# A change to a kernel

A Trainium2 kernel in raw Bass. Each change is traced through the code before it is run; then its result is given, and at the end why.

## The inputs

From the reference program:

~~~python
D_MODEL = 1024
BATCH = 1
SEQ = 256
DEPTH = 2
GRID_W = 64
CTX_LEN = 256
F_GROUPS = 4
F_GROUP_DIM = D_MODEL // 8
F_WIDTH = F_GROUPS * F_GROUP_DIM
HEAD_DIM = 64
N_HEADS = (D_MODEL // 2) // HEAD_DIM
N_KV_HEADS = N_HEADS // 4
GQ = N_HEADS // N_KV_HEADS
Q_WIDTH = N_HEADS * HEAD_DIM
KV_WIDTH = N_KV_HEADS * HEAD_DIM
KV_START = F_WIDTH + Q_WIDTH
MIX_IN = F_WIDTH + Q_WIDTH + 2 * KV_WIDTH
MIX_OUT = F_WIDTH + Q_WIDTH
Q_BLOCK = 128
ROPE_THETA = 10000.0
AXIS_ROT_DIM = HEAD_DIM // 2
ATTN_SCALE = HEAD_DIM ** -0.5
D_INNER = 2 * D_MODEL
SSM_HEAD_DIM = 64
N_SSM_HEADS = D_INNER // SSM_HEAD_DIM
N_GROUPS = 4
HEADS_PER_GROUP = N_SSM_HEADS // N_GROUPS
D_STATE = 128
D_CONV = 5
CONV_PAD = D_CONV // 2
CONV_DIM = D_INNER + 2 * N_GROUPS * D_STATE
SSM_IN = D_INNER + CONV_DIM + 2 * N_SSM_HEADS
CHUNK = 128
DT_MIN = 0.001
DT_MAX = 0.1
A_MIN = 1.0
A_MAX = 16.0
D_FF = 2816
N_EXPERTS = 8
TOP_K = 2
D_FF_EXPERT = 3584
N_EVEN = (DEPTH + 1) // 2
N_ODD = DEPTH // 2
~~~

The reference program's inputs, by name, type and shape:

~~~text
x: float32 [1, 256, 1024]
c: float32 [1, 1024]
ctx: float32 [1, 256, 1024]
c_ctx: float32 [1024]
ada_w: float32 [2, 1024, 6144]
ada_b: float32 [2, 6144]
norm_w: float32 [2, 4, 1024]
mix_in_w: float32 [1, 1024, 1280]
q_norm_w: float32 [1, 64]
k_norm_w: float32 [1, 64]
mix_out_w: float32 [1, 1024, 1024]
ffn_gu_w: float32 [1, 1024, 5632]
ffn_down_w: float32 [1, 2816, 1024]
ssm_in_w: float32 [1, 1024, 5184]
ssm_conv_w: float32 [1, 5, 3072]
ssm_conv_b: float32 [1, 3072]
ssm_dt_bias: float32 [1, 2, 32]
ssm_a_log: float32 [1, 2, 32]
ssm_d: float32 [1, 32]
ssm_norm_w: float32 [1, 2048]
ssm_out_w: float32 [1, 2048, 1024]
router_w: float32 [1, 1024, 8]
moe_gu_w: float32 [1, 8, 1024, 7168]
moe_down_w: float32 [1, 8, 3584, 1024]
~~~

## The kernel

This version passes the check below. Parts that the changes do not touch are left out, as marked.

~~~python
from contextlib import ExitStack
import numpy as np
import concourse.bass as bass
from concourse import mybir
P = 128
D_MODEL = 1024
SEQ = 256
CTX_LEN = 256
GRID_W = 64
F_GROUPS = 4
F_GROUP_DIM = D_MODEL // 8
F_WIDTH = F_GROUPS * F_GROUP_DIM
# ... lines 13 to 20 left out
N_GROUPS = 4
# ... lines 22 to 24 left out
CONV_DIM = D_INNER + 2 * N_GROUPS * D_STATE
# ... lines 26 to 30 left out
KC = D_MODEL // P
LAT, CTX = (0, 1), (2, 3)
NBLK = 4
# ... lines 34 to 44 left out
U_MIXIN = MIX_IN // UCOL
# ... lines 46 to 60 left out
S_SSMOUT = S_GRP + N_GROUPS * GROUP_UNITS - 2
# ... lines 62 to 64 left out
N_CONST = 784
# ... lines 66 to 112 left out
def build(nc, A, out):
    es = ExitStack()
    with es:
# ... lines 116 to 119 left out
        bank = [es.enter_context(nc.psum_tensor(f"bank{i}", [P, 512], F32)) for i in range(8)]
# ... lines 121 to 128 left out
        con = sb("con", [P, N_CONST])
        cols = sb("cols", [P, N_COLS])
        ada = sb("ada", [P, 2, 48, 2])
# ... lines 132 to 144 left out
        ident = con[:, C_ID:C_ID + P]
        ones = con[:, C_ONE:C_ONE + P]
        tri = [con[:, C_TF:C_TF + P], con[:, C_TB:C_TB + P]]
        strict = con[:, C_ST:C_ST + P]
        iota = con[:, C_IO:C_IO + P]
        iota8 = con[:, C_I8:C_I8 + 8]
        sel = con[:, C_SEL:C_SEL + 8]
# ... lines 152 to 164 left out
        xn = [m0.take(D_MODEL) for _ in range(2)]
# ... lines 166 to 176 left out
        t1s = [m1.take(512) for _ in range(2)]
        prob = [m1.take(512) for _ in range(2)] + t1s
        pts = [m1.take(512) for _ in range(2)]
# ... lines 180 to 198 left out
        grow = [m5.take(D_MODEL) for _ in range(4)]
        sg = [m5.take(512) for _ in range(2)]
# ... lines 201 to 203 left out
        asum = [m5.take(ACOL) for _ in range(2)]
# ... lines 205 to 226 left out
        xtok = [v3(s0.take(4 * 512), 4) for _ in range(2)]
        cbm = [a.take(512).rearrange("p (d b n) -> p d b n", d=2, b=2) for a in (s0, sx)]
        cpad = [s0.take(2 * 260).rearrange("p (s n) -> p s n", s=2) for _ in range(2)]
        cacc = [s0.take(512) for _ in range(2)]
# ... lines 231 to 239 left out
        mt = [s0.take(512) for _ in range(2)]
        dtr = mt[0][0:64, :]
        ce = [s0.take(512) for _ in range(2)]
# ... lines 243 to 247 left out
        mgrow = [o0.take(D_MODEL) for _ in range(2)]
# ... lines 249 to 254 left out
        mhb = [o0.take(MCOL) for _ in range(2)]
# ... lines 256 to 260 left out
        rw = v3(o0.take(64), 8)
        rwa = v3(o0.take(64), 8)
        lgc = o0.take(8)
# ... lines 264 to 272 left out
        gd, ge, gs, g1, g2 = (o0.take(2) for _ in range(5))
# ... lines 274 to 279 left out
        first_cap, row_of, pick = (v3(o0.take(16), 2) for _ in range(3))
        w1, w2, r1, r2 = (o0.take(2) for _ in range(4))
# ... lines 282 to 292 left out
        ld_x, ld_ctx, ld_con, ld_first, ld_vec, ld_qkw, ld_ssm, ld_rw = (
            sem(n) for n in ("ld_x", "ld_ctx", "ld_con", "ld_first", "ld_vec", "ld_qkw", "ld_ssm", "ld_rw"))
# ... lines 295 to 297 left out
        n_ss, n_rms, n_rstd, xn_ready, xt_done, xmod_done, xsplit_hi, xsplit_done = (
            sem(n) for n in ("n_ss", "n_rms", "n_rstd", "xn_ready", "xt_done", "xmod_done", "xsplit_hi", "xsplit_done"))
        lin_evac = sem("lin_evac")
# ... lines 301 to 305 left out
        grow_t, grow_ready = sem("grow_t"), sem("grow_ready")
# ... lines 307 to 314 left out
        pr_copy, cv_v, cv_acc, cv_out, tr_t, tr_copy, cb_t, cb_m = (
            sem(n) for n in ("pr_copy", "cv_v", "cv_acc", "cv_out", "tr_t", "tr_copy", "cb_t", "cb_m"))
# ... lines 317 to 320 left out
        gy_v, gy_done, gq_done, gn_t, gn_copy, gn_rms, gn_rstd, gf_v, gf_hi, gf_done = (
            sem(n) for n in ("gy_v", "gy_done", "gq_done", "gn_t", "gn_copy", "gn_rms", "gn_rstd", "gf_v", "gf_hi", "gf_done"))
# ... lines 323 to 325 left out
        rw_scaled, lg_const, rt_cnt = (sem(n) for n in ("rw_scaled", "lg_const", "rt_cnt"))
        so_half, o_sq, o_ev, ph_t, x_half = (sem(n) for n in ("so_half", "o_sq", "o_ev", "ph_t", "x_half"))
# ... lines 328 to 373 left out
        def norms(n):
            return n + 2
# ... lines 376 to 380 left out
            return GROWS.index(POSTS[n][:2])
        def post_src(n):
            b = POSTS[n][2]
            return y[:, b, :] if n < 8 else yout[:, b, :]
        def xn_of(n):
            return xn[n % 2]
        def t32_of(n):
            return (t32, t32b)[n % 2]
        def mixin_bank(u, b):
            return bank[4 * ((u + 1) % 2) + b]
        def mod_cols(m, s):
            l, w = m // 2, m % 2
            return moda[:, m, :, s], ada[:, l, 24 * w:24 * w + KC, s]
        AT_SCALE = HEAD_DIM ** -0.5
        ITERS = [("dft", i) for i in range(8)] + [("att", i) for i in range(32)]
        def at_info(i):
            s, b, h = i // 16, i // 8, i % 8
            return s, b, h, (0, 4) if s == 0 else (2, 2)
# ... lines 399 to 404 stand in the diff
        def sum_sides(a):
            return (0, 1) if a - N_ADA // 2 < ADA_FIRST else (0,)
        def pair_of(j):
            return ITERS[2 * j:2 * j + 2] if 0 <= j < N_PAIRS else []
        NQ = 8
        NST, NEV = 6, 4
        ST_BLOCKS = ((2, 3, 0), (3, 2, 1))
        CONV_X, CONV_B, CONV_C = range(4), 4, 5
        def unit_heads(g, q):
            d, hp = divmod(q, 4)
            return d, hp, d * N_SSM_HEADS + g * HPG + 2 * hp
        def state_of(d, b):
            return hst[d][b if d == 0 else 1 - b]
        ssd_order = []
        for g in range(N_GROUPS + 1):
            if g < N_GROUPS:
                ssd_order += [("x", g, 0), ("x", g, 1), ("bc", g, 0)]
            if g >= 2:
# ... lines 423 to 428 left out
        def used_by(g, k):
# ... lines 430 to 434 left out
            if g < N_GROUPS - 1:
                return a + k
            return a + min(k, 4) + max(0, k - 6)
        LIN_MIXOUT = U_MIXIN * NBLK
        LIN_SSMOUT = LIN_MIXOUT + 2 * NBLK
# ... lines 440 to 467 left out
        def _(sp):
            owner = {}
            def free(u):
                if slot(u) in owner:
                    kind, n = owner[slot(u)]
                    if kind == "ada":
# ... lines 474 to 480 left out
            def load_ada(a0, a1):
                for a in range(a0, a1):
# ... lines 483 to 485 left out
                    load(u, "ada", a, raw_ada(a), wcols(A["ada_w"][l], c * ACOL, ACOL))
                    owner[slot(u + 1)] = ("ada", a)
# ... lines 488 to 510 left out
            def load_sum(j, h):
                if sum_unit(j) is None:
                    return
                l, c = divmod(sum_unit(j), N_ADA // 2)
                if j == 1:
                    sp.wait_ge(xsplit_done, norms(8))
# ... lines 517 to 532 left out
            x0, b0, c0 = D_INNER, 2 * D_INNER, 2 * D_INNER + N_GROUPS * D_STATE
# ... lines 534 to 537 left out
            for n, (kind, g, i) in enumerate(ssd_order):
# ... lines 539 to 545 left out
                if n == 2:
                    sp.wait_ge(xsplit_done, norms(N_SSM + 4))
# ... lines 548 to 551 left out
            for i in range(2 * U_MIXOUT):
                kq, half = SSM_OUT[i]
                if i == RAW:
                    sp.wait_ge(yy_t, N_GROUPS * NQ)
                if i == RAW + 1:
                    sp.wait_ge(gn_t, N_GROUPS)
# ... lines 558 to 561 left out
            sp.dma_start(rw, A["router_w"][0].rearrange("(t p) n -> p t n", p=P)).then_inc(ld_rw, 16)
# ... lines 563 to 603 left out
        def _(pool):
# ... lines 605 to 621 left out
            pool.wait_ge(xsplit_done, norms(N_SSM + 4))
# ... lines 623 to 626 left out
            for g in range(N_GROUPS):
                def scaled_x(dst, blk, scale, d, done):
                    a = d * N_SSM_HEADS + g * HPG
                    pool.tensor_tensor(dst.rearrange("p (h q) -> p h q", h=HPG),
                                       xtok[g % 2][:, blk, :].rearrange("p (h q) -> p h q", h=HPG),
                                       scale[:, blk, a:a + HPG].unsqueeze(2).to_broadcast((P, HPG, 64)),
# ... lines 633 to 639 left out
                def ce_(q):
                    pool.wait_ge(ce_exp, g * NQ + q + 1)
                    pool.tensor_tensor(v3(ce[q % 2], 2), v3(ce[q % 2], 2),
                                       cT[g % 2].unsqueeze(1).to_broadcast((P, 2, 2 * P)), ALU.mult).then_inc(ce_ready, 1)
# ... lines 644 to 675 left out
                pool.wait_ge(fetch_ready, n + 2)
                pool.wait_ge(gat_t, 2 * n)
                pool.indirect_dma_start(out=xg_rows, out_offset=None, in_=xn_rows,
                                        in_offset=bass.IndirectOffsetOnAxis(ap=from_tok, axis=0)
                                        ).then_inc(xrows_moved, 16)
            pool.wait_ge(po_done, 10)
            pool.wait_ge(row_ready, 1)
            pool.wait_ge(rows_out, 16 * (N_EXPERTS - 1))
            for i, t in enumerate((yout, rows2)):
                for b in range(2):
                    pool.indirect_dma_start(out=t[:, b, :], out_offset=None, in_=moe_rows,
                                            in_offset=bass.IndirectOffsetOnAxis(ap=row_idx[:, 2 * i + b:2 * i + b + 1], axis=0)
                                            ).then_inc(rows_in, 16)
        @block.tensor
        def _(pe):
            mm = pe.matmul
            def tok3(o, a_hi, a_lo, w_hi, w_lo, first, last, group=True):
                kw = {} if group else {"skip_group_check": True}
# ... lines 694 to 699 stand in the diff
            pe.wait_ge(ld_vec, 16 * 7)
            pe.wait_ge(ld_con, 16)
            for t, n, c in ((vb, 96, 0), (va, 120, 1), (vc, 120, 2)):
                pe.transpose(bank[5 + c][:, 0:n], t[0:n, :], ident[0:n, 0:n]).then_inc(vec_t, 1)
            def ada_a(a):
                u = unit_of_ada(a)
                pe.wait_ge(raw_landed[slot(u)], landed[u])
                if a == 0:
                    pe.wait_ge(sc_ready, 2)
                if a > 0:
                    pe.wait_ge(ada_part, a)
                w = raw_ada(a)
                for k in range(KC):
                    for g in range(4):
                        m = mm(bank[6][32 * g:32 * g + 32, 0:P], sc[:, k, :], w[:, k, g * P:(g + 1) * P],
                               start=(k == 0), stop=(k == KC - 1), tile_position=(0, 32 * g))
                m.then_inc(ada_used, 1)
            def ada_b(a, o=bank[7], p_=part):
# ... lines 718 to 733 left out
            def norm_t(n):
                pe.wait_ge(xn_ready, n + 1)
                if n >= 2:
                    pe.wait_ge(xmod_done, norms(n - 1))
                for k in range(KC):
                    m = pe.transpose(norm_bank(n, k), xn_of(n)[:, k * P:(k + 1) * P], ident)
                m.then_inc(xt_done, 1)
            def mix_in(u, h, blocks):
                p = 2 * (S_MIXIN + u) + h
                pe.wait_ge(lo_ready, p + 1)
                for b in blocks:
                    if u == 0 and b in LAT:
                        pe.wait_ge(xsplit_done, 2 * h + b + 1)
                    elif h == 0:
                        if u == 0:
                            pe.wait_ge(xsplit_done, norms(b + 1))
                        elif u == 1 and b in CTX:
                            pe.wait_ge(xmod_done, norms(4))
                        elif u > 1:
                            pe.wait_ge(lin_evac, (u - 2) * NBLK + b + 1)
                    for t in range(4):
                        k = 4 * h + t
                        m = tok3(mixin_bank(u, b)[:, 0:UCOL], xh[:, k, b * P:(b + 1) * P],
                                 xl[:, k, b * P:(b + 1) * P], *wpart(p, t, UCOL),
                                 first=(k == 0), last=(k == KC - 1))
                if blocks[-1] == NBLK - 1:
                    m.then_inc(piece_used, 1)
# ... lines 761 to 773 stand in the diff
            norm_t(2)
            norm_t(3)
            for u, blocks in ((1, LAT), (0, CTX), (1, CTX)):
                for h in range(2):
                    mix_in(u, h, blocks)
            for u in range(2, U_MIXIN):
                for h in range(2):
                    mix_in(u, h, range(NBLK))
            pe.wait_ge(ld_first, 16)
            pe.wait_ge(lin_evac, LIN_MIXOUT)
            def dft_1(i):
                s, g = divmod(i, 4)
                if i >= 2:
                    pe.wait_ge(dft_t1s, i - 1)
                for b in range(2):
                    m = mm(bank[i % 2][:, :], px[:, 2 * s + b, g * P:(g + 1) * P], dpos[:, b, :],
                           start=(b == 0), stop=(b == 1))
                m.then_inc(dft_t1, 1)
            def dft_2(i):
# ... lines 793 to 798 left out
            def qk_t_(b):
# ... lines 800 to 805 left out
                for c in range(4):
                    a = F_WIDTH + c * P
                    pe.transpose(q_[:, c * P:(c + 1) * P], px[:, b, a:a + P], ident)
                for v in range(N_KV):
                    m = pe.transpose(k_[:, v * P:(v + 1) * P], kdup[:, b, v * P:(v + 1) * P], ident)
# ... lines 811 to 818 left out
            def att_t(i):
                nk = at_info(i)[3][1]
                pe.wait_ge(at_nrm, i + 1)
                if i >= 2:
                    pe.wait_ge(at_pt, i - 1)
                for c in range(nk):
                    m = pe.transpose(bank[2 + i % 2][:, c * P:(c + 1) * P], prob[i % 4][:, c * P:(c + 1) * P], ident)
                m.then_inc(at_t, 1)
            def att_pv(pair):
                s, b, h0, (k0, nk) = at_info(pair[0])
                pe.wait_ge(at_pt, pair[1] + 1)
                if h0 == 0 and b >= 2:
                    pe.wait_ge(at_ol, b - 1)
                for c in range(nk):
                    for i in pair:
                        h = at_info(i)[2]
                        r = (h % 2) * 64
                        a = F_WIDTH + Q_WIDTH + (N_KV + h // 4) * 64
                        m = mm(bank[4 + b % 2][r:r + 64, (h // 2) * P:(h // 2 + 1) * P], px[:, k0 + c, a:a + 64],
                               pts[i % 2][:, c * P:(c + 1) * P], start=(c == 0), stop=(c == nk - 1))
                        if c == nk - 1:
# ... lines 840 to 850 stand in the diff
                    (dft_2 if k == "dft" else att_t)(i)
                if 1 <= j <= ADA_PAIRS:
# ... lines 853 to 858 stand in the diff
            def grow_(r):
                m_, s = GROWS[r]
                if r >= 4:
                    pe.wait_ge(grow_ready, r - 1)
                    pe.wait_ge(mod_ready, 9)
                for k in range(KC):
                    m = mm(grow_bank(r, k // 4)[:, (k % 4) * P:(k % 4 + 1) * P],
                           gatec[:, m_, k, s:s + 1].to_broadcast((P, P)), ident, start=True, stop=True)
                m.then_inc(grow_t, 1)
            def mix_out(i):
                ps, r = divmod(i, N_MIXOUT // 2)
                half, q = divmod(r, 4)
                p = P_MIXOUT + i
                pe.wait_ge(lo_ready, p + 1)
                if i == N_MIXOUT // 2:
                    pe.wait_ge(grow_ready, 4)
                for b2 in range(2):
                    a = (2 * ps + b2) * P
                    for t in range(2):
                        k = 2 * q + t
                        m = tok3(bank[4 * ps + 2 * b2 + half][:, :], xh[:, k, a:a + P], xl[:, k, a:a + P],
                                 *wpart(p, t, 512), first=(k == 0), last=(k == KC - 1))
                m.then_inc(piece_used, 1)
            for i in range(N_MIXOUT):
                mix_out(i)
                if i == 1:
                    pe.wait_ge(mod_ready, 5)
                    grow_(0)
                    grow_(1)
                if i == 5:
# ... lines 889 to 896 stand in the diff
                    p = P_UP + 4 * j + 2 * kind + h
                    pe.wait_ge(lo_ready, p + 1)
                    if h == 0 and j >= 2:
                        pe.wait_ge(h_done if kind else sil_done, 2 * j - 2)
                    for c in range(2):
                        o = ffn_bank(j, 2 * kind + c)[:, n0:n1]
                        for t in range(4):
                            k = 4 * h + t
                            w_hi, w_lo = wpart(p, t, UCOL, c * P, P)
                            mm(o, w_hi, xh[:, k, n0:n1], start=(k == 0), stop=False)
                            mm(o, w_hi, xl[:, k, n0:n1], start=False, stop=False)
                            m = mm(o, w_lo, xh[:, k, n0:n1], start=False, stop=(k == KC - 1))
                    if n1 == 4 * P:
                        m.then_inc(piece_used, 1)
            def down(q):
                ps, i = divmod(q, FFN_CHUNKS)
                p = P_DOWN + q
                pe.wait_ge(lo_ready, p + 1)
                pe.wait_ge(f_lo, q + 1)
                if i == 0:
                    pe.wait_ge(h_done, FFN_CHUNKS - 2 + 2 * ps)
                for b in range(2):
                    for half in range(2):
                        m = tok3(bank[4 * (1 - ps) + 2 * b + half][:, :], fth[:, q % 4, b * P:(b + 1) * P],
                                 ftl[:, q % 4, b * P:(b + 1) * P], *wpart(p, 0, 1024, half * 512, 512),
                                 first=(i == 0), last=(i == FFN_CHUNKS - 1))
# ... lines 923 to 928 stand in the diff
            pe.wait_ge(xsplit_done, norms(8))
            up(0, 0, 2 * P, 4 * P)
            up(0, 1, 2 * P, 4 * P)
            for j in range(1, FFN_STEPS):
                up(j, 0, 0, 4 * P)
                up(j, 1, 0, 4 * P)
            for q in range(2 * FFN_CHUNKS):
                if q == 2:
                    pe.wait_ge(h_done, FFN_CHUNKS)
                if q == 4:
                    ada_sums(bank[2])
                if q == FFN_CHUNKS:
                    pe.wait_ge(ada_done, N_RAW_ADA + 1)
                if q == FFN_CHUNKS + 9:
                    pe.wait_ge(y_evac, 4)
                if q in (FFN_CHUNKS + 9, FFN_CHUNKS + 10):
                    norm_t(q - FFN_CHUNKS - 1)
                down(q)
            def z_first(i, h):
                p = 2 * (S_Z + i) + h
                pe.wait_ge(lo_ready, p + 1)
                for c in range(2):
                    for t in range(4):
                        k = 4 * h + t
                        w_hi, w_lo = wpart(p, t, UCOL, c * P, P)
                        mm(z_bank(i, c), w_hi, xh[:, k, 0:SEQ], start=(k == 0), stop=False)
                        mm(z_bank(i, c), w_hi, xl[:, k, 0:SEQ], start=False, stop=False)
                        m = mm(z_bank(i, c), w_lo, xh[:, k, 0:SEQ], start=False, stop=(k == KC - 1))
                m.then_inc(piece_used, 1)
            pe.wait_ge(xsplit_done, norms(10))
            for i in range(2):
                for h in range(2):
                    z_first(i, h)
            pe.wait_ge(y_evac, 8)
# ... lines 963 to 968 stand in the diff
                    pe.wait_ge(lo_ready, p + 1)
                    a = blocks[0] * P
                    for t in range(4):
                        k = 4 * h + t
                        m = tok3(bank[4 + blocks[0] // 2][0:64, 0:2 * P], *wpart(p, t, UCOL, 0, 64),
                                 xh[:, k, a:a + 2 * P], xl[:, k, a:a + 2 * P], first=(k == 0), last=(k == KC - 1))
                    if blocks is CTX:
                        m.then_inc(piece_used, 1)
            pe.wait_ge(dt_rows, 2)
            for b in range(NBLK):
                m = pe.transpose(bank[6][:, 64 * b:64 * b + 64], dtr[:, b * P:(b + 1) * P], ident[0:64, 0:64])
            m.then_inc(dt_cols, 1)
            def proj(kind, g, i, h):
                n = ssd_at[(kind, g, i)]
                p = 2 * (S_GRP + n) + h
                pe.wait_ge(lo_ready, p + 1)
                if h == 0 and n == 0:
                    pe.wait_ge(xmod_done, norms(12))
                for c in range(2):
                    if h == 0 and n > 0:
                        pe.wait_ge(pr_copy, 2 * n - 1 + c)
# ... lines 990 to 1000 left out
            def to_tok(g, i):
# ... lines 1002 to 1006 left out
                if i == 0 and g > 1:
                    pe.wait_ge(gn_copy, g - 1)
                if i == 0 and g == 0:
                    pe.wait_ge(zs_done, 1)
                for b in range(NBLK):
                    src = bT[:, b * P:(b + 1) * P] if i == CONV_B else \
                        xs[:, g % 2 if b in LAT else 2, i, (b % 2) * P:(b % 2 + 1) * P]
                    m = pe.transpose(bank[5 - i % 2][:, b * P:(b + 1) * P], src, ident)
# ... lines 1015 to 1037 left out
                m.then_inc(cb_t, 1)
            def bc(g, q):
                a = unit_heads(g, q)[2]
                n = g * NQ + q
                if n >= 2:
                    pe.wait_ge(ce_exp, n - 1)
                for i in range(2):
                    m = mm(bank[2 + q % 2][:, i * SEQ:(i + 1) * SEQ], selr[:, a + i:a + i + 1].to_broadcast((P, P)), aT,
                           start=True, stop=True)
                m.then_inc(bc_t, 1)
            def state_mm(g, d, j, start, stop):
                pe.wait_ge(xe_ready, g * NST + 3 * d + j + 1)
                mm(bank[4][:, :], btok[g % 2][:, ST_BLOCKS[d][j], :], xE[(3 * d + j) % 2], start=start, stop=stop
                   ).then_inc(st_t, 1)
            def state_ctx(g, d):
                pe.wait_ge(tr_copy, 5 * g + 5)
                pe.wait_ge(cb_m, g + 1)
                if g + d > 0:
                    pe.wait_ge(st_done, g * NEV + 2 * d)
# ... lines 1057 to 1062 stand in the diff
                d, hp, _ = unit_heads(g, q)
                n = g * NQ + q
                pe.wait_ge(mt_ready, n + 1)
                pe.wait_ge(ce_ready, n + 1)
                pe.wait_ge(tr_copy, 5 * g + 4)
                pe.wait_ge(st_done, g * NEV + 2 * d + 2)
                if q == 0 and g > 0:
                    pe.wait_ge(gy_v, 4 * g)
                for last in (False, True):
                    for b in range(2):
                        x, y_ = (state_of(d, b), ce) if last else (xtok[g % 2][:, b, :], mt)
                        for i in range(2):
                            a = (hp % 2) * SEQ + b * P
                            m = mm(bank[6 + hp // 2][i * 64:i * 64 + 64, a:a + P],
                                   x[:, (2 * hp + i) * 64:(2 * hp + i) * 64 + 64],
                                   y_[q % 2][:, (2 * i + b) * P:(2 * i + b + 1) * P],
                                   start=(d == 0 and hp % 2 == 0 and b == 0 and not last),
                                   stop=(d == 1 and hp % 2 == 1 and b == 1 and last), skip_group_check=True)
                m.then_inc(yy_t, 1)
            def ssm_out(i, h, blocks=LAT):
# ... lines 1083 to 1086 left out
                for b in blocks:
                    for t in range(2):
                        k = 4 * kq + 2 * h + t
                        m = tok3(out_bank(b, half)[:, :], xh16[:, k, b * P:(b + 1) * P],
                                 xl16[:, k, b * P:(b + 1) * P], *wpart(p, t, 512),
                                 first=(k == 0), last=(k == 15))
                if blocks[-1] == LAT[-1]:
                    m.then_inc(piece_used, 1)
                elif h == 1:
                    m.then_inc(so_half, 1)
            def project(g, k):
                if g == N_GROUPS:
                    if k < 4:
                        proj("z", g - 1, k // 2, k % 2)
                    if k == 6:
                        pe.wait_ge(pr_copy, 2 * len(ssd_order))
                    if k >= 6:
                        ssm_out((k - 6) // 2, (k - 6) % 2)
                    return
                if k < 4:
                    proj("x", g, k // 2, k % 2)
                elif k < 6:
# ... lines 1109 to 1119 stand in the diff
                elif k < NQ and k >= 2:
                    bc(g, k)
# ... lines 1122 to 1127 stand in the diff
                    state_lat(g, k // 2)
            def late(g, k):
                if k == 2:
                    pe.wait_ge(gq_done, g + 1)
                    pe.wait_ge(tr_copy, min(5 * (g + 2), 5 * N_GROUPS))
                    for c in range(4):
                        m = mm(bank[5][:, 0:SEQ], ones, xs[:, g % 2, c, :], start=(c == 0), stop=(c == 3))
                    m.then_inc(gn_t, 1)
            for k in range(SLOTS):
# ... lines 1137 to 1142 stand in the diff
                    if g > 0:
                        late(g - 1, k)
                    scan(g, k)
            pe.wait_ge(ce_exp, N_GROUPS * NQ)
            for i in range(2, 6):
                if i == 4:
                    late(N_GROUPS - 1, 2)
                for h in range(2):
                    ssm_out(i, h)
                if i == 4:
                    pe.wait_ge(gy_v, 4 * N_GROUPS)
                    pe.wait_ge(gn_copy, N_GROUPS)
                    for r in (4, 5):
                        grow_(r)
            for b in LAT:
# ... lines 1158 to 1163 stand in the diff
                for k in range(4 * half, 4 * half + 4):
                    m = pe.transpose(bank[4 + 2 * b + half][:, (k % 4) * P:(k % 4 + 1) * P],
                                     xres[:, b, k * P:(k + 1) * P], ident)
                m.then_inc(rx_t, 1)
            def logits(b):
                for k in range(KC):
                    if k % 4 == 0:
                        pe.wait_ge(*((rx_dve, 1) if b == 1 and k == 4 else (rx_act, 2 * b + k // 4 + 1)))
                    m = mm((bank[0], bank[4])[b][:, 0:8], xT[b][:, k, :], rwa[:, k, :], start=(k == 0), stop=(k == KC - 1))
# ... lines 1173 to 1190 stand in the diff
            mm(bank[1][:, 8:16], ones, mask[:, 0, :], start=False, stop=True).then_inc(rt_t, 1)
            mm(bank[5][:, 0:8], ones, mask[:, 0, :], start=True, stop=False)
            mm(bank[5][:, 0:8], ones, mask[:, 1, :], start=False, stop=True).then_inc(rt_cnt, 1)
            def mpiece(p, a):
                return hi[:, p % SPL, a:a + 512], lo[:, p % SPL, a:a + 512]
            def moe_swiglu(it, at_step):
                ud, cd, td = it * MOE_PIECES, C_MOE + it * MOE_STEPS, it * MOE_STEPS
                for j in range(MOE_STEPS + 2):
                    for kind in ("g", "u") if j < MOE_STEPS else ():
                        o = bank[4 if kind == "g" else 5][:, :]
                        for h in range(2):
                            p = 2 * pos_moe[(kind, j, h)]
                            if h == 0:
                                pe.wait_ge(sil_done if kind == "g" else h_done, cd + j)
                            if j == 0 and kind == "g" and h == 1:
                                pe.wait_ge(gat_lo, 2 * it + 2)
                            for t in range(4):
                                k = 4 * h + t
# ... lines 1209 to 1214 left out
                    if 1 <= j <= MOE_STEPS:
                        pe.wait_ge(h_done, cd + j)
                        wait_from(pe, ht_lo, td + max(j - 2, 0))
                        for q in range(4):
                            m = pe.transpose(bank[6 + (j - 1) % 2][:, q * P:(q + 1) * P],
                                             mhb[(j - 1) % 2][:, q * P:(q + 1) * P], ident)
# ... lines 1221 to 1250 left out
            def turn_rows(it):
                pe.wait_ge(xrows_moved, 16 * it + 16)
                pe.wait_ge(fetch_ready, it + 2)
                for k in range(KC):
                    m = pe.transpose(bank[2 + k // 4][:, (k % 4) * P:(k % 4 + 1) * P], xg_rows[:, k * P:(k + 1) * P], ident)
# ... lines 1256 to 1267 left out
            def expert(it, c, after):
                pe.wait_ge(gat_lo, 2 * it + 1)
                def at_step(j):
                    if j == 3 and c is not None:
                        pe.wait_ge(gs_ready, c + 1)
                        for b in range(2):
                            m = pe.transpose(bank[2][:, b * P:(b + 1) * P], slotg[:, b, :], ident)
# ... lines 1275 to 1305 left out
        def _(act):
# ... lines 1307 to 1312 left out
            act.dma_start(con[:, :], A["const"]).then_inc(ld_con, 16)
# ... lines 1314 to 1339 left out
            def own(ins):
                ins.then_inc(astep, 1)
                steps[0] += 1
                act.wait_ge(astep, steps[0])
# ... lines 1344 to 1364 left out
            def norm_b(n):
# ... lines 1366 to 1368 left out
                if n >= 2:
                    act.wait_ge(xsplit_done, norms(n - 1))
# ... lines 1371 to 1374 left out
                i.then_inc(xmod_done, 1)
            def norm_b_half(n, h):
# ... lines 1377 to 1382 left out
                i.then_inc(xmod_done, 1)
# ... lines 1384 to 1400 left out
            def lin_in():
                for u in range(U_MIXIN):
                    hi_to(min(2 * u + 2 + SPL, 2 * S_MIXOUT))
                    act.wait_ge(piece_used, 2 * u + 2)
                    for b in range(NBLK):
                        A_(px[:, b, u * UCOL:(u + 1) * UCOL], mixin_bank(u, b)[:, 0:UCOL], ACT.Copy
                           ).then_inc(lin_evac, 1)
# ... lines 1408 to 1442 left out
            for j in range(N_PAIRS + 2):
# ... lines 1444 to 1461 left out
            def grow_out(r):
# ... lines 1463 to 1465 left out
                i.then_inc(grow_ready, 1)
            def mix_evac(ps, half):
                act.wait_ge(piece_used, P_MIXOUT + 8 * ps + 4 * half + 4)
                for b2 in range(2):
                    A_(y[:, 2 * ps + b2, half * 512:(half + 1) * 512], bank[4 * ps + 2 * b2 + half][:, :], ACT.Copy
                       ).then_inc(lin_evac, 1)
            for i in range(N_MIXOUT):
# ... lines 1473 to 1480 left out
                if i == 7:
                    mix_evac(0, 1)
                    act.wait_ge(lin_evac, LIN_MIXOUT + 4)
# ... lines 1484 to 1493 left out
            act.wait_ge(lin_evac, LIN_SSMOUT)
# ... lines 1495 to 1554 left out
            def conv_in(g, i):
# ... lines 1556 to 1571 left out
                A_(cpad[n % 2][:, 0:ns, 2:2 + SEQ], v3(src, ns), ACT.Copy).then_inc(pr_copy, 1)
# ... lines 1573 to 1586 left out
            def zs(g, i):
                u = ssd_at[("z", g, i)]
                for c in range(2):
# ... lines 1590 to 1593 left out
                    A_(gy[:, 4 * g + 2 * i + c, :], bank[c][:, 0:SEQ], ACT.Copy).then_inc(pr_copy, 1)
                if i == 1 and g < N_GROUPS - 1:
                    zs_silu(g)
            def zs_silu(g):
                z = gy[:, 4 * g:4 * g + 4, :]
                act.wait_ge(pr_copy, 2 * ssd_at[("z", g, 1)] + 2)
                A_(z, z, ACT.Silu).then_inc(zs_done, 1)
            def norm_rms(g0, g1):
                for g in range(g0, g1):
                    act.wait_ge(gn_copy, g + 1)
# ... lines 1604 to 1614 left out
            def project(g, k):
# ... lines 1616 to 1618 left out
                if g == N_GROUPS:
# ... lines 1620 to 1635 left out
                if k == 9 and g == N_GROUPS - 1:
# ... lines 1637 to 1668 left out
            def late(g, k):
# ... lines 1670 to 1673 left out
                if k == 3:
                    act.wait_ge(gn_t, g + 1)
                    A_(ssg[g], bank[5][:, 0:SEQ], ACT.Copy).then_inc(gn_copy, 1)
# ... lines 1677 to 1685 left out
            for g in range(N_GROUPS):
# ... lines 1687 to 1690 left out
            zs_silu(N_GROUPS - 1)
            hi_to(2 * S_SSMOUT + 4 + SPL)
            norm_rms(2, 3)
            late(N_GROUPS - 1, 1)
            norm_hi(2)
            hi_to(2 * S_SSMOUT + 7 + SPL)
            late(N_GROUPS - 1, 3)
# ... lines 1698 to 1705 left out
            def out_square(b, half):
# ... lines 1707 to 1711 left out
                A_((mpjunk, yexp)[b][:, half * 512:(half + 1) * 512], out_bank(b, half)[:, :], ACT.Square,
                   accum_out=ss[:, c:c + 1]).then_inc(o_sq, 1)
# ... lines 1714 to 1752 left out
            def expert(it, c, after):
# ... lines 1754 to 1758 left out
                for j in range(MOE_STEPS + 2):
# ... lines 1760 to 1772 left out
                    if j == 3 and c is not None:
# ... lines 1774 to 1826 left out
        def _(dve):
# ... lines 1828 to 1846 left out
            def own(ins):
                ins.then_inc(vstep, 1)
                steps[0] += 1
                dve.wait_ge(vstep, steps[0])
# ... lines 1851 to 1853 left out
            def ada_take(a, o=bank[7]):
                l, c = divmod(a, N_ADA // 2)
                dve.wait_ge(ada_col, a + 1)
                TT(ada[:, l, 4 * c:4 * c + 4, :], v3(o[:, 0:8], 4),
                   cols[:, V_ADAB + l * 48 + 4 * c:V_ADAB + l * 48 + 4 * c + 4].unsqueeze(2).to_broadcast((P, 4, 2)),
                   ALU.add).then_inc(ada_done, 1)
            def norm_w(l, i):
                a = V_NORM + (l * 4 + i) * KC
                return cols[:, a:a + KC].unsqueeze(2).to_broadcast((P, KC, 2))
            def scale_cols(m):
                l, w = divmod(m, 2)
                STT(moda[:, m, :, :], ada[:, l, 24 * w + KC:24 * w + 2 * KC, :], 1.0, norm_w(l, 2 * w),
                    ALU.add, ALU.mult).then_inc(mod_ready, 1)
            def scale_half(h):
                k = slice(4 * h, 4 * h + 4)
                STT(moda[:, 0, k, :], ada[:, 0, KC + 4 * h:KC + 4 * h + 4, :], 1.0, norm_w(0, 0)[:, k, :],
                    ALU.add, ALU.mult).then_inc(mod_ready, 1)
            def gate_cols(m):
                l, w = divmod(m, 2)
                TT(gatec[:, m, :, :], ada[:, l, 24 * w + 2 * KC:24 * w + 3 * KC, :], norm_w(l, 2 * w + 1), ALU.mult
# ... lines 1874 to 1879 left out
            def norm_b(n):
                b = NORMS[n][2]
                dve.wait_ge(xmod_done, norms(n + 1))
                dve.tensor_copy(xh[:, :, b * P:(b + 1) * P], v3(t32_of(n), KC)).then_inc(xsplit_hi, 1)
                dve.wait_ge(xsplit_hi, norms(n + 1))
                TT(xl[:, :, b * P:(b + 1) * P], v3(t32_of(n), KC), xh[:, :, b * P:(b + 1) * P].bitcast(F32), ALU.subtract
                   ).then_inc(xsplit_done, 1)
            def norm_b_half(n, h):
                k, o = slice(4 * h, 4 * h + 4), slice(n * P, (n + 1) * P)
                t = v3(t32_of(n), KC)[:, k, :]
                dve.wait_ge(xmod_done, 2 * h + n + 1)
# ... lines 1891 to 1893 left out
            def post(n):
# ... lines 1895 to 1899 left out
                dve.wait_ge(grow_ready, grow_of(n) + 1)
# ... lines 1901 to 1904 left out
            def post_out(b):
                n = 8 + b
                for half in range(2):
                    dve.wait_ge(o_sq, 2 * b + half + 1)
                    dve.tensor_copy(yout[:, b, half * 512:(half + 1) * 512], out_bank(b, half)[:, :]).then_inc(o_ev, 1)
# ... lines 1910 to 1914 left out
                dve.wait_ge(o_ev, 2 * b + 2)
                dve.wait_ge(grow_ready, 5)
# ... lines 1917 to 1940 left out
            dve.wait_ge(lin_evac, LIN_MIXOUT)
# ... lines 1942 to 1950 left out
            def qk_2(b):
                dve.wait_ge(qk_rms, b + 1)
                own(dve.reciprocal(qrs[:, b, :], qrms[:, b, :]))
                own(TT(heads(b), heads(b), qrs[:, b, :].unsqueeze(2).to_broadcast((P, 10, 64)), ALU.mult))
                TT(heads(b, 0, 8), heads(b, 0, 8), qkw[:, 0:1, :].to_broadcast((P, 8, 64)), ALU.mult)
                own(TT(heads(b, 8, 10), heads(b, 8, 10), qkw[:, 1:2, :].to_broadcast((P, 2, 64)), ALU.mult))
            def qk_3(b):
                if b in LAT:
                    x = px[:, b, F_WIDTH:F_WIDTH + 640].rearrange("p (h n two) -> p h n two", n=32, two=2)
                    x1, x2 = x[:, :, :, 0], x[:, :, :, 1]
                    c, s = (rope[:, i, b, :].unsqueeze(1).to_broadcast((P, 10, 32)) for i in range(2))
# ... lines 1962 to 1968 left out
            def qk_4(b):
                a = F_WIDTH + Q_WIDTH
                dve.tensor_copy(kdup[:, b, :].rearrange("p (v two n) -> p v two n", v=2, two=2),
                                px[:, b, a:a + 2 * 64].rearrange("p (v n) -> p v n", v=2).unsqueeze(2)
                                .to_broadcast((P, 2, 2, 64))).then_inc(qk_ready, 1)
# ... lines 1974 to 2005 left out
            for j in range(N_PAIRS + 2):
# ... lines 2007 to 2046 left out
            def ada_rows(j, h):
                a = sum_unit(j)
                if a is None:
# ... lines 2050 to 2072 left out
            own(dve.tensor_reduce(by_32, ident.rearrange("p (a j) -> p j a", a=4), AX.X, ALU.add))
# ... lines 2074 to 2088 left out
            for q in range(2 * FFN_CHUNKS):
# ... lines 2090 to 2092 left out
                if q == 4:
                    dve.wait_ge(ada_col, N_RAW_ADA + 1)
                    bias = cols[:, V_ADAB + 56:V_ADAB + 96]
                    TT(ada[:, 1, 8:16, :].rearrange("p (u c) s -> p u c s", u=2),
                       bank[2][:, 0:16].rearrange("p (u s c) -> p u c s", u=2, s=2),
                       v3(bias[:, 0:8], 2).unsqueeze(3).to_broadcast((P, 2, 4, 2)), ALU.add)
                    TT(ada[:, 1, 16:48, :], bank[2][:, 16:48].unsqueeze(2).to_broadcast((P, 32, 2)),
                       bias[:, 8:40].unsqueeze(2).to_broadcast((P, 32, 2)), ALU.add).then_inc(ada_done, 1)
# ... lines 2101 to 2125 left out
            TT(v3(st1, NBLK), v3(bank[6][:, 0:256], NBLK), dbias.unsqueeze(1).to_broadcast((P, NBLK, 64)), ALU.add
# ... lines 2127 to 2145 left out
            STT(dta[:, :, :], dt_[:, :, :], 1.0, arow.unsqueeze(1).to_broadcast((P, NBLK, 64)), ALU.mult, ALU.mult
                ).then_inc(dt_a, 1)
            TT(selr, ident[:, 0:64], ident[:, 64:128], ALU.add).then_inc(dt_x, 1)
            def conv(g, i):
# ... lines 2150 to 2152 left out
                dve.wait_ge(pr_copy, 2 * conv_unit(g, i) + i % 2 + 1)
# ... lines 2154 to 2174 left out
            def project(g, k):
                lo_to(used_by(g - 1, k) + SPL - 1)
                if g == N_GROUPS:
# ... lines 2178 to 2184 left out
                if k == 9:
                    dve.wait_ge(cb_t, g + 1)
                    for d in range(2):
                        i = TT(cbm[g % 2][:, d, :, :], v3(bank[4][:, 0:2 * P], 2),
                               tri[d].unsqueeze(1).to_broadcast((P, 2, P)), ALU.mult)
# ... lines 2190 to 2192 left out
            def seg(g, q):
# ... lines 2194 to 2198 left out
                TT(per_unit(mt[q % 2]), per_unit(bank[2 + q % 2][:, :]),
                   acum[:, 0:2, a:a + 2].rearrange("p b i -> p i b").unsqueeze(3).to_broadcast((P, 2, 2, P)), ALU.max
                   ).then_inc(sg_ready, 1)
            def mul(g, q):
                d = q // 4
                dve.wait_ge(mt_exp, g * NQ + q + 1)
                TT(per_unit(mt[q % 2]), per_unit(mt[q % 2]),
                   cbm[g % 2][:, d, :, :].unsqueeze(1).to_broadcast((P, 2, 2, P)), ALU.mult).then_inc(mt_ready, 1)
            def state(g, d):
# ... lines 2208 to 2212 left out
                own(TT(v3(h1, HPG), v3(h0, HPG), cdec[:, ST_BLOCKS[d][2], a:a + HPG].unsqueeze(2).to_broadcast((P, HPG, 64)),
# ... lines 2214 to 2251 left out
                    dve.wait_ge(dt_e, 5)
                    own(TT(eE[:, :, :], eE[:, :, :], dt_[:, :, :], ALU.mult))
                    TT(eE[:, 2, 0:32], eE[:, 2, 0:32], cdec[:, 3, 0:32], ALU.mult)
                    TT(eE[:, 3, 32:64], eE[:, 3, 32:64], cdec[:, 2, 32:64], ALU.mult).then_inc(dt_x, 1)
                    dve.wait_ge(dt_e, 6)
                    own(TT(own_bias, own_bias, acum[:, 0:2, :], ALU.add))
            for g in range(N_GROUPS):
                for k in range(SLOTS):
                    scan(g, k)
            lo_to(2 * S_SSMOUT + 3 + SPL)
            gated(N_GROUPS - 1)
            lo_to(2 * S_SSMOUT + 4 + SPL)
            norm_ab(2)
            norm_lo(2)
            lo_to(2 * S_SSMOUT + 7 + SPL)
            norm_ab(3)
            lo_to(2 * S_SSMOUT + 9 + SPL)
            norm_lo(3)
# ... lines 2270 to 2280 stand in the diff
                n = N_MOE + b
                dve.wait_ge(n_rms, n + 1)
                own(dve.reciprocal(rstd[:, n:n + 1], rms[:, n:n + 1]))
                dve.wait_ge(lg_t, b + 1)
                own(STT(lg[:, b, :], (bank[0], bank[4])[b][:, 0:8], rstd[:, n:n + 1], lgc, ALU.mult, ALU.add))
                own(dve.max(top[:, b, :], lg[:, b, :]))
                own(dve.max_index(idx8[:, b, :], top[:, b, :], lg[:, b, :]))
            own(dve.tensor_copy(idxf[:, :, :], idx8[:, :, :]))
            own(TT(sel12, iota8.unsqueeze(1).unsqueeze(1).to_broadcast((P, 2, 2, 8)),
                   idxf[:, :, 0:2].unsqueeze(3).to_broadcast((P, 2, 2, 8)), ALU.is_equal))
            TT(mask[:, :, :], sel1, sel2, ALU.add).then_inc(rt_v, 1)
            TT(gd, top[:, :, 1], top[:, :, 0], ALU.subtract).then_inc(rt_v, 1)
            dve.wait_ge(rt_v, 1)
            own(TS(posm[:, :, :], mask[:, :, :], -1000.0, 1000.0, ALU.mult, ALU.add))
            dve.wait_ge(rt_t, 1)
            own(TT(posm[:, :, :], v3(bank[1][:, 0:16], 2), posm[:, :, :], ALU.add))
            def picks(e):
                for b in range(2):
# ... lines 2299 to 2318 left out
            def rows_of_tokens():
                own(TS(first_cap[:, :, :], posm[:, :, :], float(CAP), None, ALU.is_lt))
                own(TS(first_cap[:, :, N_EXPERTS - 1:], first_cap[:, :, N_EXPERTS - 1:], 0.0, None, ALU.mult))
                own(STT(row_of[:, :, :], iota8.unsqueeze(1).to_broadcast((P, 2, 8)), float(P), posm[:, :, :], ALU.mult, ALU.add))
# ... lines 2323 to 2343 left out
            def expert(e, it, c, after):
# ... lines 2345 to 2349 left out
                for j in range(MOE_STEPS + 2):
# ... lines 2351 to 2362 left out
                    if j == 2 and c is None and isinstance(it, int):
# ... lines 2364 to 2366 left out
                    if j == 1 and c is not None:
# ... lines 2368 to 2464 left out
~~~

## The check

Each version is built for the chip and then run in the instruction-level simulator with its race detector on. The run must end, and the outputs must be finite and agree with the reference within bounds. A version can fail by a data race, a semaphore race, a deadlock, NaN or inf, wrong values, a read of memory that it has not written, or a refusal by the build. The simulator fills memory that was never written with NaN and refuses most reads of bytes that still belong to an earlier tile. The race detector takes semaphore waits and drains, with what follows from them, as order. Queue order serves between TensorE's matmuls and transposes, except in the row-tile case below; on another engine it does not order a compute instruction's write after an earlier compute instruction's read, whatever the distance. It also counts as data races, when nothing orders them, two engines on one PSUM bank and 32-partition quadrant, reads included; two matmuls from different row tiles of one tiling mode into one bank and quadrant; and two Pool instructions in which different Q7 cores both read or both write the same 16 partitions, the cores being counted from each operand's start partition. A wait on an engine's compute instruction covers its earlier compute instructions. Most reads of SBUF or PSUM bytes last written under another tensor's name are refused, padding included.

## Change 1, to the kernel above

~~~diff
--- before.py
+++ after.py
@@ -399,6 +399,7 @@
         def qk_banks(b):
             return (bank[0], bank[1]) if b % 2 else (bank[4], bank[5])
         N_PAIRS = len(ITERS) // 2
+        CTX_PAIR = 4 + 8
         assert ADA_PAIRS <= N_PAIRS
         def sum_unit(j):
             return N_RAW_ADA + j - 1 if 1 <= j <= N_SUM_ADA else None
@@ -694,6 +695,9 @@
                 mm(o, a_hi, w_hi, start=first, stop=False, **kw)
                 mm(o, a_hi, w_lo, start=False, stop=False, **kw)
                 return mm(o, a_lo, w_hi, start=False, stop=last, **kw)
+            def fill(o, n):
+                for _ in range(n):
+                    mm(o, ident, con[:, 0:256], start=True, stop=True)
             def wpart(p, t, n, off=0, width=None):
                 a = t * n + off
                 return hi[:, p % SPL, a:a + (width or n)], lo[:, p % SPL, a:a + (width or n)]
@@ -761,13 +765,16 @@
             ada_a(0)
             ada_a(1)
             ada_b(0)
+            fill(bank[4][:, 0:256], 4)
             norm_t(0)
             norm_t(1)
             ada_a(2)
             ada_b(1)
             ada_b(2)
+            fill(bank[4][:, 0:256], 2)
             ada_a(3)
             ada_b(3)
+            fill(bank[4][:, 0:256], 7)
             pe.wait_ge(ada_done, ADA_FIRST)
             for h in range(2):
                 mix_in(0, h, LAT)
@@ -840,11 +847,14 @@
                             m.then_inc(at_pv, 1)
             for j in range(N_PAIRS + 2):
                 if j == 4:
+                    fill(bank[4][:, 0:256], 6)
                     for b in range(NBLK):
                         qk_t_(b)
                     pe.wait_ge(qk_tc, 2 * NBLK)
                 for k, i in pair_of(j):
                     (dft_1 if k == "dft" else att_s)(i)
+                if j >= CTX_PAIR:
+                    fill(bank[7][:, 256:512], 1 if j % 4 else 2 if j < N_PAIRS else 3)
                 if ("att" in [k for k, _ in pair_of(j - 2)]):
                     att_pv([i for _, i in pair_of(j - 2)])
                 for k, i in pair_of(j - 1):
@@ -853,6 +863,7 @@
                     ada_b(ADA_FIRST + j - 1)
                 if j < ADA_PAIRS:
                     ada_a(ADA_FIRST + j)
+            fill(bank[7][:, 256:512], 6)
             pe.wait_ge(at_ol, 4)
             pe.wait_ge(dft_lo, 8)
             pe.wait_ge(ada_done, N_RAW_ADA)
@@ -889,8 +900,13 @@
                     pe.wait_ge(grow_ready, 2)
                     grow_(2)
                     grow_(3)
+                if i == 12:
+                    pe.wait_ge(lin_evac, LIN_MIXOUT + 4)
+                    fill(bank[0][:, 0:256], 4)
                 if i in (12, 13):
                     norm_t(i - 8)
+            pe.wait_ge(xmod_done, norms(5))
+            fill(bank[0][:, 0:256], 7)
             pe.wait_ge(xsplit_done, norms(6))
             def up(j, kind, n0, n1):
                 for h in range(2):
@@ -923,6 +939,7 @@
                 m.then_inc(piece_used, 1)
             up(0, 0, 0, 2 * P)
             pe.wait_ge(lin_evac, LIN_SSMOUT)
+            fill(bank[4][:, 0:256], 3)
             norm_t(6)
             norm_t(7)
             up(0, 1, 0, 2 * P)
@@ -963,6 +980,8 @@
             norm_t(10)
             norm_t(11)
             for blocks, n in ((LAT, 10), (CTX, 12)):
+                if blocks is CTX:
+                    fill(bank[5][:, 0:256], 5)
                 pe.wait_ge(xsplit_done, norms(n))
                 for h in range(2):
                     p = 2 * S_DT + h
@@ -1057,6 +1076,8 @@
                 state_mm(g, d, 0, True, False)
                 state_mm(g, d, 1, False, True)
             def state_lat(g, d):
+                if g == N_GROUPS - 1 and d == 0:
+                    fill(bank[5][:, 256:512], 3)
                 pe.wait_ge(st_done, g * NEV + 2 * d + 1)
                 state_mm(g, d, 2, True, True)
             def yy(g, q):
@@ -1109,11 +1130,20 @@
                     proj("bc", g, 0, k - 4)
                 elif g > 1:
                     proj("z", g - 1, (k - 6) // 2, k % 2)
+                if k == 9 and g == 0:
+                    fill(bank[2][:, 0:256], 3)
                 if k >= 5:
                     to_tok(g, k - 5)
                 if k == 9:
+                    if g == 0:
+                        fill(bank[2][:, 0:256], 3)
                     cb(g)
+            def late_fill(g, n):
+                pe.wait_ge(*((pr_copy, 12) if g == 0 else (gn_copy, N_GROUPS - 1)))
+                fill(bank[0][:, 0:256] if g == 0 else bank[5][:, 256:512], n)
             def scan(g, k):
+                if (g, k) == (N_GROUPS - 1, 5) or g == 0 and k in (6, 7):
+                    late_fill(g, 3)
                 if k == 0:
                     bc(g, 0)
                     bc(g, 1)
@@ -1122,6 +1152,8 @@
                 if k in (1, 3):
                     state_ctx(g, k // 2)
                 project(g + 1, k)
+                if g == 0 and k >= 6 or g == N_GROUPS - 1 and k in (4, 5):
+                    late_fill(g, 3)
                 if k >= 2:
                     yy(g, k - 2)
                 if k in (1, 3):
@@ -1137,6 +1169,7 @@
                 project(0, k)
                 if k == 6:
                     decay_sums()
+            fill(bank[2][:, 0:256], 4)
             pe.wait_ge(dt_x, 3)
             for g in range(N_GROUPS):
                 for k in range(SLOTS):
@@ -1158,6 +1191,13 @@
                 for i in (6, 7):
                     for h in range(2):
                         ssm_out(i, h, (b,))
+                if b == 0:
+                    pe.wait_ge(ld_rw, 16)
+                    pe.wait_ge(grow_ready, 6)
+                    for k in range(KC):
+                        m = mm(bank[7][:, 0:8], ada[:, 1, 24 + k, 0:1].to_broadcast((P, P)), rw[:, k, :],
+                               start=(k == 0), stop=(k == KC - 1))
+                    m.then_inc(lg_const, 1)
             def rows_t(b, half):
                 pe.wait_ge(*((po_done, 9 + b) if half else (x_half, b + 1)))
                 pe.wait_ge(grow_ready, 5 + b)
@@ -1173,18 +1213,15 @@
                 m.then_inc(lg_t, 1)
             rows_t(0, 0)
             rows_t(0, 1)
-            pe.wait_ge(ld_rw, 16)
-            pe.wait_ge(o_sq, 3)
-            pe.wait_ge(o_ev, 3)
-            for k in range(KC):
-                m = mm(bank[1][:, 0:8], ada[:, 1, 24 + k, 0:1].to_broadcast((P, P)), rw[:, k, :],
-                       start=(k == 0), stop=(k == KC - 1))
-            m.then_inc(lg_const, 1)
+            fill(bank[7][:, 256:512], 7)
             rows_t(1, 0)
             pe.wait_ge(rw_scaled, 1)
             logits(0)
             rows_t(1, 1)
+            pe.wait_ge(o_ev, 4)
+            fill(bank[2][:, 0:256], 2)
             logits(1)
+            fill(bank[2][:, 0:256], 4)
             pe.wait_ge(rt_v, 1)
             mm(bank[1][:, 0:8], strict, mask[:, 0, :], start=True, stop=True)
             mm(bank[1][:, 8:16], strict, mask[:, 1, :], start=True, stop=False)
@@ -2270,11 +2307,11 @@
             lo_to(P_MOE)
             dve.wait_ge(ld_rw, 16)
             TT(rwa[:, :, :], rw[:, :, :], moda[:, 3, :, 0:1].to_broadcast((P, KC, 8)), ALU.mult).then_inc(rw_scaled, 1)
+            dve.wait_ge(lg_const, 1)
+            own(dve.tensor_copy(lgc, bank[7][:, 0:8]))
             post_out(0)
             lo_moe(0, 0)
             post_out(1)
-            dve.wait_ge(lg_const, 1)
-            own(dve.tensor_copy(lgc, bank[1][:, 0:8]))
             dve.wait_ge(rx_t, 4)
             dve.tensor_copy(xT[1][:, 4:8, :], v3(bank[7][:, :], 4)).then_inc(rx_dve, 1)
             for b in range(2):
~~~

### Trace

1. Hunks in order.
- `CTX_PAIR = 12`.
- `fill(o, n)`: n matmuls `ident` by `con[:, 0:256]`, start and stop both true, no increment.
- Start: fills of bank 4 (4, 2, 7) around `norm_t(0)`, `norm_t(1)`, `ada_a`, `ada_b`.
- Attention: bank 4 at j == 4; bank 7 columns 256:512 for j >= 12, and 6 after the loop.
- Mix-out: at i == 12 a wait `lin_evac, LIN_MIXOUT + 4` and bank 0; after the loop a wait `xmod_done, norms(5)` and bank 0.
- FFN: bank 4 after `lin_evac, LIN_SSMOUT`.
- dt: bank 5 before the CTX pass.
- `state_lat(3, 0)`: bank 5, columns 256:512.
- `project(0, 9)`: bank 2, twice; `late_fill`: bank 0 for g == 0, bank 5 for g == 3, with waits.
- Before `dt_x, 3`: bank 2.
- `lg_const` matmuls move from bank 1 to bank 7, between the two `ssm_out` blocks; waits `o_sq, 3` and `o_ev, 3` go.
- Bank 7 and bank 2 fills around the logits; the DVE copy of `lgc` moves before `post_out(0)`.

2. Is a fill legal? It has K = 128, M = 128, N = 256, fp32 into one bank: 1 KiB of 2 KiB. Its operands are `con` in SBUF, already waited on by `pe.wait_ge(ld_con, 16)`. It opens and closes its own group. `start` clears the written bits of the whole bank, so each use needs a bank with no open accumulation, and no reader on another engine.

3. Bank 4 at the start. `mixin_bank(0, 0)` is bank 4, first written by `mix_in(0, 0, LAT)`, after the third fill. The vector transposes use banks 5, 6, 7; `ada_a` 6; `ada_b` 7. `norm_bank` is not shown. `mix_in(0, 0, LAT)` writes bank 4 while the second halves of norms 0 and 1 may be unread, which points to those norms being elsewhere.

4. Bank 4 at j == 4. `lin_evac, LIN_MIXOUT` has cleared the mix-in data. The next instructions, `qk_t_(0)`, write bank 4 themselves; `att_pv` reaches bank 4 only later. `dft_2`'s banks are left out; no printed line puts them in 4.

5. Bank 7 from j == 12: can DVE still read `ada_b`'s result there? `ada_take` reads `bank[7][:, 0:8]`, and columns 256:512 do not separate the accesses, because the Trainium skill's PSUM page makes a collision a matter of bank and quadrant. The summed units cover bias columns 56 to 96, which are 10 units, so `N_RAW_ADA` is 14; `sum_sides` gives two units both sides, so `ADA_FIRST` is 4. ADA_PAIRS then is 10, and the last `ada_b(13)` is issued at the end of j == 10. The direct wait for the take of unit 13, `pe.wait_ge(ada_done, N_RAW_ADA)`, comes after the fills. Before the fill at j == 12, PE has passed `at_nrm` >= 14 at j == 11 and the waits of `att_s` for items 16 and 17. Those would carry the order if DVE takes unit 13 in its iteration 10 or early in 11. Its loop body is left out. The suspicion stays open, with no printed line showing the race.

6. Mix-out. Pass 0 writes banks 0 to 3; its four evacuations are `LIN_MIXOUT + 4`, which PE now awaits. `mix_evac(0, 1)` runs at ACT's i == 7, so no cycle. Norm 4 then uses its bank; `xmod_done, norms(5)` is its completed read, and `xt_done` for it is already issued. Bank 0 is safe if norm 5 lies elsewhere, as the alternation by two in `norm_t` suggests.

7. FFN. `up(0, 0, 0, 2 * P)` runs before `LIN_SSMOUT` is awaited, so it is likely not in bank 4; all eight mix-out evacuations precede the fill. Closed by `pe.wait_ge(lin_evac, LIN_SSMOUT)`.

8. dt. LAT writes bank 4, CTX bank 5. `norm_t(10)` and `norm_t(11)` follow `y_evac, 8`, so they fit banks 0 to 3. `z_first` probably had banks 4 to 7. The ACT lines for z are left out.

9. Bank 2 around `decay_sums`. `bc` is bank 2's visible user, and comes after. `decay_sums`' banks are left out; the fills at k == 9 and before `dt_x, 3` would race if its results were still being read from bank 2. No printed line shows that use.

10. `late_fill(0)`. `ssd_order` gives three units for g = 0 and three for g = 1, two copies each: 12. `project(1, 5)` issues the last projection before k == 6, and no z projection follows for g = 1, so bank 0 is idle. Could the wait hang, since it precedes `bc(0, 6)`? It would if ACT does the last `conv_in` after the exp of q = 6. That order is left out; `proj` already requires the preceding unit's copies at the next even slot.

11. Bank 5 in g == 3. `state_ctx(3, 0)` waits `tr_copy` >= 20, so all five transposes of group 3 are copied; `to_tok(3, 0)` waited `gn_copy` >= 2. At k == 2 `late(2, 2)` writes bank 5; the fills at k = 4 and 5 await `gn_copy` >= 3, which is ACT's read. Closed.

12. `lg_const`. PE has passed `gy_v` 16 before the grow matmuls; `grow_ready` >= 6 covers their evacuation, so bank 7 is free. `rw` is awaited through `ld_rw`; its DMA follows the last SSM load, which `ssm_out(7, 1, (0,))` has already needed. DVE waits for `lg_const` before `post_out(0)`; the matmuls precede `ssm_out` for b = 1 and need nothing from `post_out`. A cycle would need ACT to make grow row 5 after the second block; that line is left out.

13. Is DVE's read of bank 7 ordered before the fill of 7? `rows_t(0, 1)` waits `po_done` >= 9. `post_out(0)` follows the `own` copy on DVE, so that wait covers it, given that the increment is DVE's. `rows_t(1, 1)` waits 10 and writes bank 7 later. Closed likewise.

14. Removed `o_sq, 3` and `o_ev, 3`: who protects bank 0 for `logits(0)`? `post_out(0)` awaits `o_sq` 2 and makes `o_ev` 2; `po_done` >= 9 follows. Bank 1 is written only after `rt_v`. The bank 2 fills follow `o_ev` >= 4, which itself follows `o_sq` >= 4.

15. Forecast: the printed lines order the reshaped router code and the late fills. The riskiest access is bank 7 at j == 12, resting on attention waits preceding `ada_done`; next is bank 2 before `dt_x, 3`. Neither is shown to race, so a pass is the likelier result, with a PSUM conflict as the leading alternative and a hang at `pr_copy, 12` behind it.

Verdict before the run: it passes the check (chance of passing: 63 in 100).

### Result

The version passed the check. It also gave the right result on a Trainium2 chip.

## Why change 1 passed

A near version failed with a data race:

~~~text
PsumBankConflict: PSUM bank conflict (core 0): PE WRITE(bank5) and the earlier Activation READ(bank5) both use PSUM bank 5, partitions 0-31, and nothing orders them: the earlier instruction is Activation instruction #740 and engine PE is only synchronized with Activation instructions through #737.
Prior Instruction I-12168 : ACT Activation wait:S[gn_t]>=3 out=[dt.float32@raw_set+12032:[[12288, 128], [1, 256]]] in=[dt.float32@bank5_set:[[512, 128], [1, 256]], 0, 1, 0] func=ActivationFunctionType.Copy  update:S[gn_copy]++1
[cut]
~~~

From that version to this one:

~~~diff
--- before.py
+++ after.py
@@ -1077,5 +1077,5 @@
                 state_mm(g, d, 1, False, True)
             def state_lat(g, d):
-                if g == N_GROUPS - 1:
+                if g == N_GROUPS - 1 and d == 0:
                     fill(bank[5][:, 256:512], 3)
                 pe.wait_ge(st_done, g * NEV + 2 * d + 1)
@@ -1140,6 +1140,5 @@
                     cb(g)
             def late_fill(g, n):
-                if g == 0:
-                    pe.wait_ge(pr_copy, 12)
+                pe.wait_ge(*((pr_copy, 12) if g == 0 else (gn_copy, N_GROUPS - 1)))
                 fill(bank[0][:, 0:256] if g == 0 else bank[5][:, 256:512], n)
             def scan(g, k):
~~~

The easiest place to break is bank 5 in the last group. Just before `scan(3, 2)`, `late(2, 2)` sums into `bank[5][:, 0:SEQ]` and raises `gn_t` to 3. ACT then copies that bank out and raises `gn_copy` to 3. A fill of `bank[5][:, 256:512]` touches other columns but the same bank and all four quadrants. The Trainium skill's PSUM page says to guard by bank and quadrant, not by address, and the message applies that rule.

Three places fill bank 5 in this group. `state_lat(3, 0)` runs at k == 1, before `late(2, 2)`. By then PE has waited for `tr_copy` >= 20 in `state_ctx(3, 0)` and for `gn_copy` >= 2 in `to_tok(3, 0)`, so earlier contents are read. At k == 4 and 5 `late_fill` waits for `(gn_copy, N_GROUPS - 1)`, that is 3.

The near version also filled in `state_lat(3, 1)` at k == 3, just after `late(2, 2)`, and its `late_fill` waited only for g == 0. Its message names the ACT Copy waiting `gn_t` >= 3 as the unordered read. The PE instruction's id is cut; likely it is the k == 3 fill, the first after that sum. `and d == 0` removes it, and the new wait guards the rest.

The trace in hindsight. The forecast was right. Step 11 holds: `gn_copy` >= 3 orders the bank 5 fills after ACT's read, and `tr_copy` >= 20 covers the earlier one. It left out that `and d == 0` drops the k == 3 fill. Step 8 does not close its own hunk: it names no wait for bank 5, which the CTX fill writes. Steps 3, 4, 5, 6, 7, 9, 10, 12 and 13 rest partly on left-out lines or a guess. The pass settles in the simulator the doubts at bank 7 for j == 12, bank 2 before `dt_x, 3`, and the possible hang at `pr_copy, 12`. Step 15 ranked bank 7 riskiest, whereas the near version broke on bank 5.

To carry over. When dummy matmuls are added to an apparently idle PSUM bank, place each one against the last read of that bank by another engine and find the wait between them; unused columns give no protection.
